# A change to a kernel

A Trainium2 kernel in Tile for eight cores. Each change is traced through the code before it is run; then its result is given, and at the end why.

## The inputs

From the reference program:

~~~python
D_MODEL = 1024
BATCH = 1
SEQ = 256
DEPTH = 2
SSD_HEADS = 16
SSD_HEAD_DIM = 64
SSD_WIDTH = SSD_HEADS * SSD_HEAD_DIM
SSD_GROUPS = 4
SSD_STATE = 128
CONV_K = 4
SSD_CHUNK = 128
CONV_DIM = SSD_WIDTH + 2 * SSD_GROUPS * SSD_STATE
ATT_HEADS = 16
ATT_HEAD_DIM = 64
ATT_WIDTH = ATT_HEADS * ATT_HEAD_DIM
ATT_BRANCHES = ((128, 1), (512, 4), (2048, 16))
BAND_BLOCK = 128
MIX_WIDTH = SSD_WIDTH + ATT_WIDTH
IN_PROJ = SSD_WIDTH + CONV_DIM + SSD_HEADS + 3 * ATT_WIDTH
D_FF = 2816
EPS = 1e-6
kernel_name = "hymba_ssd_dilated_macaron"
_drawn_inputs = setup_float32
def setup_float32(seed: int = 0) -> dict:
    key = jax.random.key(0)
    ks = jax.random.split(key, 24)
    f = jnp.float32
    def normal(k, shape, scale):
        return jax.random.normal(k, shape, f) * scale
    def gain(k, shape):
        return 1.0 + 0.02 * jax.random.normal(k, shape, f)
    dt = jnp.exp(jax.random.uniform(ks[10], (DEPTH, SSD_HEADS), f)
                 * (math.log(0.1) - math.log(0.001)) + math.log(0.001))
    return {
        "x": jax.random.normal(ks[0], (BATCH, SEQ, D_MODEL), f),
        "ffn1_norm": gain(ks[1], (DEPTH, D_MODEL)),
        "ffn1_w_gate": normal(ks[2], (DEPTH, D_MODEL, D_FF), D_MODEL ** -0.5),
        "ffn1_w_up": normal(ks[3], (DEPTH, D_MODEL, D_FF), D_MODEL ** -0.5),
        "ffn1_w_down": normal(ks[4], (DEPTH, D_FF, D_MODEL), D_FF ** -0.5),
        "mix_norm": gain(ks[5], (DEPTH, D_MODEL)),
        "w_in": normal(ks[6], (DEPTH, D_MODEL, IN_PROJ), D_MODEL ** -0.5),
        "conv_w": normal(ks[7], (DEPTH, CONV_K, CONV_DIM), CONV_K ** -0.5),
        "conv_b": normal(ks[8], (DEPTH, CONV_DIM), 0.02),
        "dt_bias": dt + jnp.log(-jnp.expm1(-dt)),
        "a_log": jnp.log(jax.random.uniform(ks[11], (DEPTH, SSD_HEADS), f, 1.0, 16.0)),
        "d_skip": gain(ks[12], (DEPTH, SSD_HEADS)),
        "ssd_norm": gain(ks[13], (DEPTH, SSD_WIDTH)),
        "q_norm": gain(ks[14], (DEPTH, ATT_HEAD_DIM)),
        "k_norm": gain(ks[15], (DEPTH, ATT_HEAD_DIM)),
        "w_out": normal(ks[16], (DEPTH, MIX_WIDTH, D_MODEL), MIX_WIDTH ** -0.5),
        "ffn2_norm": gain(ks[17], (DEPTH, D_MODEL)),
        "ffn2_w_gate": normal(ks[18], (DEPTH, D_MODEL, D_FF), D_MODEL ** -0.5),
        "ffn2_w_up": normal(ks[19], (DEPTH, D_MODEL, D_FF), D_MODEL ** -0.5),
        "ffn2_w_down": normal(ks[20], (DEPTH, D_FF, D_MODEL), D_FF ** -0.5),
    }
def setup_float32(seed=0):
    import zlib
    import numpy as np
    out = dict(_drawn_inputs(seed))
    spreads = {}
    factors = {'ffn1_norm': 3.906,
     'd_skip': 32.189,
     'ssd_norm': 12.201,
     'q_norm': 29.007,
     'k_norm': 28.73,
     'ffn2_norm': 5.934,
     'conv_b': 3.195,
     'a_log': 2.781}
    for name, (base, spread) in spreads.items():
        noise = np.random.default_rng([zlib.crc32(name.encode()), seed]).standard_normal(out[name].shape)
        drawn = base * np.exp(spread * noise) if base else spread * noise
        out[name] = __import__('jax').numpy.asarray(drawn.astype(out[name].dtype))
    for name, factor in factors.items():
        out[name] = (out[name] * factor).astype(out[name].dtype)
    return out
def setup_inputs():
    return {k: jnp.asarray(v).astype(jnp.bfloat16) for k, v in setup_float32(0).items()}
~~~

## The kernel

This version passes the check below.

~~~python
from concourse import mybir
import concourse.bass as bass
F32 = mybir.dt.float32
F16 = mybir.dt.float16
BF16 = mybir.dt.bfloat16
I32 = mybir.dt.int32
A = mybir.AluOpType
AF = mybir.ActivationFunctionType
AX = mybir.AxisListType.X
CORES = ("core_a", "core_b", "hbm")
EPS = 1e-6
LN2, LN3 = 0.6931471805599453, 1.0986122886681098
def input_shard_spec():
    return {
        "ffn1_w_gate": (None, None, CORES),
        "ffn1_w_up": (None, None, CORES),
        "ffn1_w_down": (None, CORES, None),
        "ffn2_w_gate": (None, None, CORES),
        "ffn2_w_up": (None, None, CORES),
        "ffn2_w_down": (None, CORES, None),
    }
def is_ap(x):
    return hasattr(x, "offset") and hasattr(x, "ap") and hasattr(x, "free_size")
def region(ap):
    dims = [(int(s), int(n)) for s, n in ap.ap]
    row = dims[0][0]
    off = int(ap.offset)
    if row <= 0:
        return ap.name, 0, 128, 0, 1 << 30
    scale = mybir.dt.size(ap.dtype)
    p0, f0 = divmod(off, row)
    ext = sum(s * (n - 1) for s, n in dims[1:])
    return ap.name, p0, p0 + dims[0][1], f0 * scale, (f0 + ext + 1) * scale
class Op:
    __slots__ = ("eng", "dur", "lat", "fn", "preds", "succs", "level", "start", "end", "bonus", "n", "at")
class Plan:
    def __init__(self):
        self.ops, self.touch, self.bonus, self.avail = [], {}, 0.0, {}
    def add(self, eng, dur, lat, fn, writes, reads):
        o = Op()
        o.eng, o.dur, o.lat, o.fn, o.bonus, o.n = eng, dur, lat, fn, self.bonus, len(self.ops)
        o.preds, o.succs, o.at = set(), [], 0.0
        for w, group in ((True, writes), (False, reads)):
            for ap in group:
                name, p0, p1, f0, f1 = region(ap)
                if name in self.avail:
                    o.at = max(o.at, self.avail[name])
                hist = self.touch.setdefault(name, [])
                for q, qw, a0, a1, b0, b1 in hist:
                    if q is not o and (w or qw) and a0 < p1 and p0 < a1 and b0 < f1 and f0 < b1:
                        o.preds.add(q)
                if w:
                    hist[:] = [e for e in hist if not (p0 <= e[2] and e[3] <= p1 and f0 <= e[4] and e[5] <= f1
                                                       and e[0] is not o)]
                hist.append((o, w, p0, p1, f0, f1))
        for q in o.preds:
            q.succs.append(o)
        self.ops.append(o)
        return o
    def schedule(self):
        for o in reversed(self.ops):
            o.level = o.dur + o.lat + max((s.level for s in o.succs), default=0.0)
        left = {o: len(o.preds) for o in self.ops}
        ready = {}
        free = {}
        for o in self.ops:
            if not left[o]:
                ready.setdefault(o.eng, []).append((o.at, o))
        order = []
        n = len(self.ops)
        while len(order) < n:
            best = None
            for e, lst in ready.items():
                if not lst:
                    continue
                f = free.get(e, 10.3)
                lo = min(max(f, r) for r, _ in lst)
                r, o = max(((r, o) for r, o in lst if max(f, r) <= lo + 0.12), key=lambda ro: (ro[1].level + ro[1].bonus, -ro[1].n))
                st = max(f, r)
                if best is None or st < best[0]:
                    best = (st, r, o, e)
            st, r, o, e = best
            ready[e].remove((r, o))
            o.start, o.end = st, st + o.dur
            free[e] = o.end
            order.append(o)
            for s in o.succs:
                left[s] -= 1
                if not left[s]:
                    t = max(max(q.end + (0.0 if q.eng == s.eng == "PE" else q.lat) for q in s.preds), s.at)
                    ready.setdefault(s.eng, []).append((t, s))
        order.sort(key=lambda o: (o.start, o.n))
        return order
class K:
    def __init__(self, tc, ins, outs):
        self.tc, self.nc, self.ins, self.outs = tc, tc.nc, ins, outs
        self.plan = Plan()
        self.tiles = {}
    def pe(self, *mms):
        nc = self.nc
        dur, writes, reads = 0.0, [], []
        for o, a, b, st, sp in mms:
            c = max(b.free_size(), 128) / 1950.0
            dur += c * 4 if b.dtype == F32 else c
            writes.append(o)
            reads += [a, b]
        def fn():
            for o, a, b, st, sp in mms:
                nc.tensor.matmul(o, a, b, start=st, stop=sp)
        self.plan.add("PE", dur, 0.2, fn, writes, reads)
    def rec(self, eng, method, args, kw):
        h = self.nc.vector if eng == "DVE" else self.nc.scalar
        writes, reads, n = [], [], 0
        for i, x in list(enumerate(args)) + list(kw.items()):
            if is_ap(x):
                (writes if i in (0, "out", "accum_out") else reads).append(x)
                n = max(n, x.free_size())
        if eng == "DVE":
            dur = 0.07 + 0.00104 * n
        else:
            dur = 0.095 + 0.00083 * n + (0.09 if "accum_out" in kw or is_ap(kw.get("bias")) else 0.0)
        self.plan.add(eng, dur, 0.14, lambda: getattr(h, method)(*args, **kw), writes, reads)
    def tt(self, out, in0, in1, op):
        self.rec("DVE", "tensor_tensor", (), dict(out=out, in0=in0, in1=in1, op=op))
    def ts(self, out, in0, s1, op0, s2=None, op1=None):
        kw = dict(out=out, in0=in0, scalar1=s1, scalar2=s2, op0=op0)
        if op1 is not None:
            kw["op1"] = op1
        self.rec("DVE", "tensor_scalar", (), kw)
    def stt(self, out, in0, scalar, in1, op0, op1):
        self.rec("DVE", "scalar_tensor_tensor", (), dict(out=out, in0=in0, scalar=scalar, in1=in1, op0=op0, op1=op1))
    def vcopy(self, out, in_):
        self.rec("DVE", "tensor_copy", (), dict(out=out, in_=in_))
    def red(self, out, in_, op, **kw):
        self.rec("DVE", "tensor_reduce", (), dict(out=out, in_=in_, axis=AX, op=op, **kw))
    def act(self, out, in_, func, **kw):
        self.rec("ACT", "activation", (out, in_, func), kw)
    def scopy(self, out, in_):
        self.rec("ACT", "copy", (out, in_), {})
    def send(self, dst, src, after, **kw):
        n = 0.2 if src.free_size() == 1 else 0.8
        def fn():
            s = self.cc.sems[self.nsem]
            self.nsem += 1
            inc = self.cc.remote_dma_broadcast_einops(dst, src, remote_sem=s, **kw)
            self.cc.wait_inc(s, inc, acquire=[after])
        self.plan.add("X", n, 0.95, fn, [after], [src])
    def st(self, name, shape, dt):
        if name not in self.tiles:
            self.tiles[name] = self.const.tile(shape, dt, name=name)
        return self.tiles[name]
    def wk(self, h, name, shape, dt):
        return self.st(f"{name}_h{h}", shape, dt)
    def rsqrt(self, h, x, scale, shape, tag):
        t = self.wk(h, tag + "t", shape, F32)
        self.act(t[:], x, AF.Ln, bias=self.eps[:], scale=float(scale))
        self.act(t[:], t[:], AF.Exp, scale=-0.5)
        return t
    def sigmoid(self, e, x, n):
        self.act(e, x, AF.Exp, scale=-1.0)
        self.act(e, e, AF.Ln, bias=self.one[0:n])
        self.act(e, e, AF.Exp, scale=-1.0)
    def loads(self):
        nc, ins, cp = self.nc, self.ins, self.const
        pid = nc.sync.partition_id()
        grp = nc.sync.snap(pid // 2)
        q = nc.sync
        clock = [9.9]
        hist = []
        limit = [3.0]
        def ld(out, in_, us, gate=True, late=False):
            if late:
                def fn():
                    q.dma_start(out=out, in_=in_)
                clock[0] += us
                o = self.plan.add("SP", 0.0, us + 2.0, fn, [out], [])
                o.at = max(o.at, clock[0] - us)
                return
            i, tot = len(hist), us
            while i and tot + hist[i - 1][1] <= limit[0]:
                i -= 1
                tot += hist[i][1]
            if gate and i:
                q.value_load(hist[i - 1][0])
            q.dma_start(out=out, in_=in_)
            clock[0] += us
            self.plan.avail[out.name] = clock[0] + 0.9
            if gate:
                hist.append(((out if len(out.shape) == 2 else out[:, 0])[0:1, 0:2].bitcast(I32), us))
        x = ins["x"]
        self.xin = []
        for h in range(2):
            t = cp.tile([128, 1024], BF16, name=f"xin{h}")
            ld(t[:], x[0, h * 128:(h + 1) * 128, :], 0.8, False)
            self.xin.append(t)
        self.nw = cp.tile([128, 3, 2, 8], BF16, name="nw")
        for i, n in enumerate(("ffn1_norm", "mix_norm", "ffn2_norm")):
            nc.scalar.dma_start(out=self.nw[:, i], in_=ins[n].rearrange("l (p k) -> p l k", k=8))
        self.plan.avail[self.nw.name] = 13.0
        self.wg, self.wu, self.wd, self.wm, self.wo = {}, {}, {}, {}, {}
        def ffn_w(key, l, f, late=False):
            if key == (1, 1):
                g, u, d = self.wg[0, 0], self.wu[0, 0], self.wd[0, 0]
            else:
                g = [cp.tile([128, 4, 352], BF16, name=f"wg{key}{a}") for a in range(2)]
                u = [cp.tile([128, 4, 352], BF16, name=f"wu{key}{a}") for a in range(2)]
                d = [cp.tile([128, 1024], BF16, name=f"wd{key}{a}") for a in range(3)]
            gs = ins[f + "_w_gate"][l].rearrange("(p k) n -> p k n", k=8)
            us = ins[f + "_w_up"][l].rearrange("(p k) n -> p k n", k=8)
            ds_ = ins[f + "_w_down"][l]
            for t, s in ((g, gs), (u, us)):
                for a in range(2):
                    ld(t[a][:], s[:, a * 4:a * 4 + 4], 1.1, late=late)
            for a, n in enumerate((128, 128, 96)):
                ld(d[a][0:n], ds_[a * 128:a * 128 + n], 0.75, late=late)
            self.wg[key], self.wu[key], self.wd[key] = g, u, d
        def mix_w(l):
            src = ins["w_in"][l].rearrange("(p k) n -> p k n", k=8)
            w = {}
            t = cp.tile([128, 8, 386], BF16, name=f"wqkv{l}")
            ld(t[:, :, 384:386], src[:, :, bass.ds(pid * 2 + 3072, 2)], 0.45, False)
            for j, o in enumerate((3088, 4112, 5136)):
                ld(t[:, :, j * 128:(j + 1) * 128], src[:, :, bass.ds(pid * 128 + o, 128)], 1.46)
            w["qkv"] = t
            for n, (o, r) in (("B", (2048, grp)), ("C", (2560, grp)), ("xs", (1024, pid))):
                t = cp.tile([128, 8, 128], BF16, name=f"w{n}{l}")
                ld(t[:], src[:, :, bass.ds(r * 128 + o, 128)], 1.46)
                w[n] = t
            t = cp.tile([128, 8, 128], BF16, name=f"wz{l}")
            ld(t[:], src[:, :, bass.ds(pid * 128, 128)], 1.46)
            w["z"] = t
            o = [cp.tile([128, 1024], BF16, name=f"wo{l}{a}") for a in range(2)]
            for a in (1, 0):
                ld(o[a][:], ins["w_out"][l, bass.ds(pid * 128 + 1024 * a, 128), :], 0.75)
            self.wm[l], self.wo[l] = w, o
        def small():
            g = nc.gpsimd
            pg = g.partition_id()
            gg = g.snap(pg // 2)
            self.cw = cp.tile([8, 3, 128], BF16, name="cw")
            self.cbi = cp.tile([2, 3, 128], BF16, name="cbi")
            self.nr = cp.tile([2, 3, 128], BF16, name="nr")
            self.sr = cp.tile([1, 3, 2, 2], BF16, name="sr")
            w4 = ins["conv_w"].rearrange("l k (s x) -> (l k) s x", s=4)
            b4 = ins["conv_b"].rearrange("l (s x) -> l s x", s=4)
            def sml(out, in_):
                g.dma_start(out=out, in_=in_)
                clock2[0] += 0.6
                self.plan.avail[out.name] = clock2[0]
            clock2 = [16.0]
            self.xo = cp.tile([16, 2, 1024], BF16, name="xo")
            sml(self.xo[:], x[0].rearrange("(h r) d -> r h d", h=2)[bass.ds(pg * 16, 16)])
            sml(self.cw[:, 0:2], w4[:, 2:4, bass.ds(gg * 128, 128)])
            sml(self.cw[:, 2], ins["conv_w"].rearrange("l k c -> (l k) c")[:, bass.ds(pg * 128, 128)])
            for i, n in enumerate(("dt_bias", "a_log", "d_skip")):
                sml(self.sr[:, i], ins[n][:, bass.ds(pg * 2, 2)].unsqueeze(0))
            sml(self.cbi[:, 0:2], b4[:, 2:4, bass.ds(gg * 128, 128)])
            sml(self.cbi[:, 2], ins["conv_b"][:, bass.ds(pg * 128, 128)])
            for i, n in enumerate(("q_norm", "k_norm")):
                sml(self.nr[:, i].rearrange("l (a e) -> l a e", a=2), ins[n][:, :].unsqueeze(1).to_broadcast([2, 2, 64]))
            sml(self.nr[:, 2], ins["ssd_norm"][:, bass.ds(pg * 128, 128)])
        ffn_w((0, 0), 0, "ffn1")
        self.small = small
        mix_w(0)
        limit[0] = 2.3
        ffn_w((0, 1), 0, "ffn2")
        ffn_w((1, 0), 1, "ffn1")
        mix_w(1)
        self.late = lambda: ffn_w((1, 1), 1, "ffn2", True)
    def consts(self):
        nc, cp = self.nc, self.const
        G = nc.gpsimd
        dist = cp.tile([128, 256], I32, name="dist")
        rows = cp.tile([128, 128], I32, name="rows")
        cols = cp.tile([128, 128], I32, name="cols")
        self.wrm = cp.tile([128, 128], BF16, name="wrm")
        self.eps = cp.tile([128, 1], F32, name="epst")
        self.one = cp.tile([128, 1], F32, name="onet")
        G.memset(self.eps[:], EPS)
        G.memset(self.one[:], 1.0)
        G.iota(dist[:], pattern=[[-1, 256]], base=128, channel_multiplier=1)
        G.memset(self.wrm[:], 1.0)
        self.small()
        G.iota(rows[:], pattern=[[0, 128]], base=0, channel_multiplier=1)
        G.iota(cols[:], pattern=[[1, 128]], base=0, channel_multiplier=0)
        self.onesD = cp.tile([128, 128], BF16, name="onesD")
        self.ones = cp.tile([128, 128], BF16, name="ones")
        G.memset(self.onesD[:], 1.0 / 1024)
        G.memset(self.ones[:], 1.0)
        self.qz, self.Xz, self.Stz, self.cbuf, self.kbuf, self.vbuf = [], [], [], [], [], []
        for i in range(2):
            self.cbuf.append(cp.tile([128, 3, 259], F16, name=f"cbuf{i}"))
            self.kbuf.append(cp.tile([128, 256], F16, name=f"kbuf{i}"))
            self.vbuf.append(cp.tile([128, 2, 384], F16, name=f"vbuf{i}"))
            self.qz.append(cp.tile([128, 2, 128], F16, name=f"qz{i}"))
            self.Xz.append(cp.tile([128, 384], F16, name=f"Xz{i}"))
            self.Stz.append(cp.tile([128, 384], F16, name=f"Stz{i}"))
            G.memset(self.cbuf[i][:, :, 0:3], 0.0)
            for t in (self.vbuf, self.qz, self.Xz, self.Stz):
                G.memset(t[i][:], 0.0)
        dg = dist[:, 128:256]
        self.idf = cp.tile([128, 128], F32, name="idf")
        self.idh = cp.tile([128, 128], F16, name="idh")
        self.idb = cp.tile([128, 128], BF16, name="idb")
        self.id1k = cp.tile([128, 128], F16, name="id1k")
        self.triu = cp.tile([128, 128], F32, name="triu")
        self.ts(self.idh[:], dg, 0.0, A.is_equal)
        self.vcopy(self.idb[:], self.idh[:])
        self.vcopy(self.idf[:], self.idh[:])
        self.ts(self.triu[:], dg, 0.0, A.is_le)
        self.ts(self.id1k[:], self.idh[:], 1024.0, A.mult)
        m = cp.tile([128, 256], I32, name="cm")
        m2 = cp.tile([128, 256], I32, name="cm2")
        m4 = cp.tile([128, 256], F32, name="cm4")
        m16 = cp.tile([128, 256], F32, name="cm16")
        c = cp.tile([128, 256], F32, name="cc")
        ts, tt = self.ts, self.tt
        ts(m[:], dist[:], 15, A.bitwise_and)
        ts(m16[:], m[:], 0.0, A.is_equal)
        self.sel = []
        for s in (0.5, 1.0):
            t = cp.tile([128, 16], F16, name=f"sel{len(self.sel)}")
            ts(t[:], m16[:, 128:144], s, A.mult)
            self.sel.append(t)
        self.pair = cp.tile([128, 128], F32, name="pair")
        tt(rows[:], rows[:], cols[:], A.bitwise_xor)
        ts(rows[:], rows[:], 111, A.bitwise_and)
        ts(self.pair[:], rows[:], 0.0, A.is_equal)
        ts(m2[:], dist[:], 3, A.bitwise_and)
        ts(m4[:], m2[:], 0.0, A.is_equal)
        tt(c[:], m4[:], m16[:], A.add)
        ts(m4[:], dist[:], 128.0, A.is_le)
        tt(c[:], c[:], m4[:], A.add)
        ts(m4[:], dist[:], 0.0, A.is_ge)
        tt(c[:], c[:], m4[:], A.mult)
        ts(m4[:], c[:], 2.0, A.is_equal, LN2 / 1024, A.mult)
        ts(m16[:], c[:], 3.0, A.is_equal, LN3 / 1024, A.mult)
        tt(m4[:], m4[:], m16[:], A.add)
        ts(m16[:], c[:], 0.0, A.is_equal, -65504.0, A.mult)
        self.amask = cp.tile([128, 256], F16, name="amask")
        tt(self.amask[:], m4[:], m16[:], A.add)
        self.nwf = cp.tile([128, 3, 2, 8], F32, name="nwf")
        self.vcopy(self.nwf[:], self.nw[:])
    def vec_setup(self):
        cp = self.const
        b = self.bank[1][1][:, 384:512]
        vt = cp.tile([128, 36], F32, name="vt")
        self.pe(*[(b[:, j * 8:j * 8 + 8], self.cw[:, j], self.idb[0:8, 0:8], True, True) for j in range(3)])
        self.pe(*[(b[:, 24 + 2 * j:26 + 2 * j], self.cbi[:, j], self.idb[0:2, 0:2], True, True) for j in range(3)],
                *[(b[:, 30 + 2 * j:32 + 2 * j], self.nr[:, j], self.idb[0:2, 0:2], True, True) for j in range(3)])
        self.vcopy(vt[:], b[:, 0:36])
        sm = cp.tile([128, 3, 2, 2], F32, name="sm")
        self.pe((b[:, 64:76], self.ones[0:1, :], self.sr[:].rearrange("o a b c -> o (a b c)"), True, True))
        self.vcopy(sm[:].rearrange("p a b c -> p (a b c)"), b[:, 64:76])
        self.vt, self.dgw, self.dgd, self.qkn, self.dtb, self.aneg = vt, {}, {}, {}, {}, {}
        def diag(out, col, i):
            if i % 2:
                self.act(out, self.idb[:], AF.Copy, scale=col)
            else:
                self.ts(out, self.idb[:], col, A.mult)
        for l in range(2):
            t = [cp.tile([128, 4, 128], BF16, name=f"dgw{l}{j}") for j in range(3)]
            for j in range(3):
                for k in range(4):
                    r = j * 8 + l * 4 + k
                    diag(t[j][:, k], vt[:, r:r + 1], k)
            self.dgw[l] = t
            dc = cp.tile([128, 1], F32, name=f"dc{l}")
            for a in range(2):
                self.vcopy(dc[a * 64:(a + 1) * 64], sm[a * 64:(a + 1) * 64, 2, l, a:a + 1])
            d = cp.tile([128, 128], BF16, name=f"dgd{l}")
            diag(d[:], dc[:], 0)
            self.dgd[l] = d
            q = cp.tile([128, 1], F32, name=f"qkn{l}")
            self.stt(q[:], vt[:, 30 + l:31 + l], 0.125, vt[:, 32 + l:33 + l], A.mult, A.mult)
            self.qkn[l] = q
            self.dtb[l] = sm[:, 0, l]
            a = cp.tile([128, 2], F32, name=f"an{l}")
            self.act(a[:], sm[:, 1, l], AF.Exp)
            self.ts(a[:], a[:], -1.0, A.mult)
            self.aneg[l] = a
        self.xres = []
        for h in range(2):
            p = b
            self.pe(*[(p[:, k * 16:(k + 1) * 16], self.xo[:, h, k::8], self.idb[0:16, 0:16], True, True) for k in range(8)])
            t = cp.tile([128, 128], F32, name=f"xres{h}")
            self.vcopy(t[:], p)
            self.xres.append(t)
    def first_norm(self, h):
        x = self.xin[h]
        sq = self.wk(h, "part", [128, 1024], F16)
        ss = self.wk(h, "fss", [128, 1], F32)
        self.act(sq[:], x[:], AF.Square, accum_out=ss[:])
        r = self.rsqrt(h, ss[:], 1.0 / 1024, [128, 1], "fr")
        dr = self.wk(h, "fdr", [128, 128], F16)
        self.ts(dr[:], self.idh[:], r[:], A.mult)
        H = self.hbuf[1][h]
        for b in range(2):
            p = self.bank[h][b]
            self.pe(*[(p[:, k * 128:(k + 1) * 128], x[:, b * 4 + k::8], dr[:], True, True) for k in range(4)])
            for kk in range(4):
                k = b * 4 + kk
                o, s, w = H[:, k * 128:(k + 1) * 128], p[:, kk * 128:(kk + 1) * 128], self.nwf[:, 0, 0, k:k + 1]
                if b:
                    self.act(o, s, AF.Copy, scale=w)
                else:
                    self.ts(o, s, w, A.mult)
        return lambda k: H[:, k * 128:(k + 1) * 128]
    def ffn(self, key, h, Hk):
        wg, wu, wd = self.wg[key], self.wu[key], self.wd[key]
        a = self.wk(h, "ffa", [128, 3, 128], F16)
        ms = [128, 128, 96]
        pg, pu, p0, p1 = self.bank[h]
        sil = self.wk(h, "sA", [128, 384], F32)
        gc = self.wk(h, "sB", [128, 384], F32)
        ex = self.wk(h, "sC", [128, 384], F32)
        def proj(p, w, mt):
            m = ms[mt]
            self.pe(*[(p[0:m, mt * 128:mt * 128 + 128], w[k // 4][:, k % 4, mt * 128:mt * 128 + m], Hk(k),
                       k == 0, k == 7) for k in range(8)])
        for mt in range(3):
            proj(pg, wg, mt)
        for mt in range(3):
            proj(pu, wu, mt)
        for lo, hi in ((0, 2), (2, 3)):
            m = ms[hi - 1]
            c = slice(lo * 128, hi * 128)
            self.ts(gc[0:m, c], pg[0:m, c], -40.0, A.max)
            self.sigmoid(ex[0:m, c], gc[0:m, c], m)
            self.tt(sil[0:m, c], ex[0:m, c], gc[0:m, c], A.mult)
            self.tt(a[0:m, lo:hi].rearrange("p a b -> p (a b)"), sil[0:m, c], pu[0:m, c], A.mult)
        for mt in range(3):
            m = ms[mt]
            for n, p in enumerate((p0, p1)):
                self.pe((p[:], a[0:m, mt], wd[mt][0:m, n * 512:(n + 1) * 512], mt == 0, mt == 2))
        part = self.wk(h, "part", [128, 1024], F16)
        self.evac(part, (p0, p1))
        return part
    def evac(self, part, pp):
        self.scopy(part[:, 0:512], pp[0][:])
        self.vcopy(part[:, 512:1024], pp[1][:])
    def mixer(self, l, h, H):
        wm, wo = self.wm[l], self.wo[l]
        Hk = lambda k: H[:, k::8]
        b0, b1, b2, b3 = self.bank[h]
        wk = lambda n, s, d: self.wk(h, n, s, d)
        small = [128, 2]
        pt = b1
        self.pe(*[(pt[:, 0:386], Hk(k), wm["qkv"][:, k], k == 0, k == 7) for k in range(8)])
        x, na, e, dt, adt = (wk(n, small, F32) for n in ("dx", "dna", "de", "ddt", "dadt"))
        self.tt(x[:], pt[:, 384:386], self.dtb[l], A.add)
        self.stt(na[:], x[:], -1.0, x[:], A.mult, A.min)
        self.act(e[:], na[:], AF.Exp)
        self.act(e[:], e[:], AF.Ln, bias=self.one[:])
        self.stt(dt[:], x[:], 0.0, e[:], A.max, A.add)
        self.tt(adt[:], dt[:], self.aneg[l][:], A.mult)
        cb = self.cbuf[l]
        vc, ex = wk("sB", [128, 384], F32), wk("sC", [128, 384], F32)
        sil = wk("csil", [128, 384], F16)
        for j, n in enumerate(("B", "C", "xs")):
            c = slice(j * 128, (j + 1) * 128)
            self.pe(*[(b0[:, c], wm[n][:, k], Hk(k), k == 0, k == 7) for k in range(8)])
            self.scopy(cb[:, j, 3 + h * 128:3 + (h + 1) * 128], b0[:, c])
            self.pe(*[(b2[:, c], self.dgw[l][j][:, k], cb[:, j, h * 128 + k:h * 128 + k + 128], k == 0, k == 3) for k in range(4)])
            self.ts(vc[:, c], b2[:, c], self.vt[:, 24 + 2 * j + l:25 + 2 * j + l], A.add, -40.0, A.max)
            if j:
                c = slice(0, 256) if j == 1 else c
                self.sigmoid(ex[:, c], vc[:, c], 128)
                self.tt(sil[:, c], ex[:, c], vc[:, c], A.mult)
        BT, CT, xsT = (sil[:, j * 128:(j + 1) * 128] for j in range(3))
        pz = b2[:, 384:512]
        self.pe(*[(pz, wm["z"][:, k], Hk(k), k == 0, k == 7) for k in range(8)])
        zc, ze, sz, szn = (wk(n, [128, 128], F32) for n in ("zc", "ze", "sz", "szn"))
        self.ts(zc[:], pz, -40.0, A.max)
        self.sigmoid(ze[:], zc[:], 128)
        self.tt(sz[:], ze[:], zc[:], A.mult)
        self.ts(szn[:], sz[:], self.vt[:, 34 + l:35 + l], A.mult)
        pac = b3[:, 0:256]
        self.pe((b0[:, 388:390], self.triu[:], adt[:], True, True))
        for a in range(2):
            self.pe((pac[:, a * 128:(a + 1) * 128], adt[:, a:a + 1].to_broadcast([128, 128]), self.triu[:], True, True))
        acs = wk("acs", small, F32)
        self.vcopy(acs[:], b0[:, 388:390])
        seg = wk("seg", [128, 2, 128], F32)
        for a in range(2):
            self.ts(seg[:, a], pac[:, a * 128:(a + 1) * 128], acs[:, a:a + 1], A.subtract, 0.0, A.min)
        dec, decm = wk("dec", [128, 2, 128], F16), wk("decm", [128, 2, 128], F16)
        self.act(dec[:], seg[:], AF.Exp)
        self.tt(decm[:], dec[:], self.triu[:].unsqueeze(1).to_broadcast([128, 2, 128]), A.mult)
        qsq, ss4, qh = wk("qsq", [128, 4, 64], F32), wk("ss4", [128, 4], F32), wk("qh", [128, 4, 64], F16)
        self.act(qsq[:].rearrange("p a e -> p (a e)"), pt[:, 0:256], AF.Square)
        self.red(ss4[:], qsq[:], A.add)
        r4 = self.rsqrt(h, ss4[:], 1.0 / 64, [128, 4], "r4")
        self.tt(qh[:], pt[:, 0:256].rearrange("p (a e) -> p a e", a=4), r4[:].unsqueeze(2).to_broadcast([128, 4, 64]), A.mult)
        pq = b3[:, 256:512]
        for a in range(2):
            self.pe((pq[:, a * 128:(a + 1) * 128], qh[:, 2 * a:2 * a + 2].rearrange("p a e -> p (a e)"), self.idh[:], True, True))
        qz, kT, vb = self.qz[h], self.kbuf[l], self.vbuf[l]
        for a in range(2):
            s = slice(a * 64, (a + 1) * 64)
            self.ts(qz[s, a], pq[s, 0:128], self.qkn[l][s], A.mult)
        self.scopy(kT[:, h * 128:(h + 1) * 128], pq[:, 128:256])
        self.scopy(vb[:, h].rearrange("p (a x) -> p a x", a=2)[:, :, 0:64], pt[:, 256:384].rearrange("p (a e) -> p a e", a=2))
        nb = h + 1
        nk = 128 * nb
        P, dr = wk("P", [128, 2, 256], F16), wk("dr", [128, 2, 128], F16)
        nm, den, rd = (wk(n, small, F32) for n in ("nm", "den", "rd"))
        for a in range(2):
            o = b0[:, a * nk:(a + 1) * nk]
            self.pe((o, self.id1k[:], self.amask[:, 256 - nk:256], True, False), (o, qz[:, a], kT[:, 0:nk], False, True))
        self.red(nm[:], b0[:, 0:2 * nk].rearrange("p (a k) -> p a k", a=2), A.max, negate=True)
        for a in range(2):
            self.act(P[:, a, 0:nk], b0[:, a * nk:(a + 1) * nk], AF.Exp, bias=nm[:, a:a + 1], accum_out=den[:, a:a + 1])
        self.rec("DVE", "reciprocal", (rd[:], den[:]), {})
        for a in range(2):
            self.ts(dr[:, a], self.idh[:], rd[:, a:a + 1], A.mult)
        pb = b2
        X = self.Xz[h]
        xv = lambda t: t[:].rearrange("p (a x) -> p a x", a=2)[:, :, 0:64]
        self.pe((pb[:, 0:128], BT, CT, True, True))
        M = wk("M", [128, 2, 128], F16)
        self.tt(M[:], decm[:], pb[:, 0:128].unsqueeze(1).to_broadcast([128, 2, 128]), A.mult)
        self.pe((pb[:, 128:256], xsT, self.idh[:], True, True))
        self.tt(xv(X), pb[:, 128:256].rearrange("p (a e) -> p a e", a=2), dt[:].unsqueeze(2).to_broadcast([128, 2, 64]), A.mult)
        py = b3[:, 0:128]
        if h == 1:
            ec, C2 = wk("ec", [128, 2, 128], F16), wk("C2", [128, 2, 128], F16)
            self.act(ec[:], pac.rearrange("p (a t) -> p a t", a=2), AF.Exp)
            self.tt(C2[:], ec[:], CT.unsqueeze(1).to_broadcast([128, 2, 128]), A.mult)
        seq = [(self.dgd[l][:], xsT)]
        if h == 1:
            seq += [(self.Stz[l][:, a * 128:(a + 1) * 128], C2[:, a]) for a in range(2)]
        seq += [(X[:, a * 128:(a + 1) * 128], M[:, a]) for a in range(2)]
        self.pe(*[(py, u, v, i == 0, i == len(seq) - 1) for i, (u, v) in enumerate(seq)])
        ys, yz, ysq = wk("ys", [128, 128], F16), wk("yz", [128, 128], F32), wk("ysq", [128, 128], BF16)
        self.tt(ys[:], py, szn[:], A.mult)
        self.tt(yz[:], py, sz[:], A.mult)
        self.act(ysq[:], yz[:], AF.Square)
        pss, ssy = b2[:, 256:257], wk("ssy", [128, 1], F32)
        self.pe((pss, ysq[:], self.ones[:, 0:1], True, True))
        self.vcopy(ssy[:], pss)
        self.send(self.rQ[h][:], ssy[:], self.rQ[h][:], rearrange="R (S t) d -> S (R t) d")
        if h == 0:
            self.pe((pb[:, 256:384], BT, self.idh[:], True, True))
            Bt, Xd = wk("Bt", [128, 128], F16), wk("Xd", [128, 2, 64], F16)
            self.scopy(Bt[:], pb[:, 256:384])
            self.tt(Xd[:], xv(X), decm[:, :, 127:128].to_broadcast([128, 2, 64]), A.mult)
            self.pe((pb[:, 384:512], Bt[:], Xd[:].rearrange("p a e -> p (a e)"), True, True))
            self.scopy(xv(self.Stz[l]), pb[:, 384:512].rearrange("p (a e) -> p a e", a=2))
        n2 = nb * 128
        PT = wk("PT", [128, 512], F16)
        for a in range(2):
            self.pe(*[(b0[:, a * n2 + b * 128:a * n2 + (b + 1) * 128], P[:, a, b * 128:(b + 1) * 128], dr[:, a], True, True)
                      for b in range(nb)])
        self.scopy(PT[:, 0:n2], b0[:, 0:n2])
        self.vcopy(PT[:, n2:2 * n2], b0[:, n2:2 * n2])
        pya = b3[:, 128:256]
        seq = [(a, b) for a in range(2) for b in range(nb)]
        self.pe(*[(pya, vb[:, b, a * 128:(a + 1) * 128], PT[:, (a * nb + b) * 128:(a * nb + b + 1) * 128],
                   i == 0, i == len(seq) - 1) for i, (a, b) in enumerate(seq)])
        ya = wk("ya", [128, 128], F16)
        self.scopy(ya[:], pya)
        parta, part = wk("part", [128, 1024], F16), wk("parts", [128, 1024], F16)
        for src, w, pp, out in ((ya, wo[1], (b0, b1), parta), (ys, wo[0], (b2, b3), part)):
            for n in range(2):
                self.pe((pp[n][:], src[:], w[:, n * 512:(n + 1) * 512], True, True))
            if src is ya:
                self.evac(out, pp)
                self.send(self.rA[h][:], parta[:], self.rA[h][:], rearrange="R (S t) d -> S (R t) d")
            else:
                self.evac(out, pp)
        self.send(self.rS[h][:], part[:], self.rS[h][:], rearrange="R (S t) d -> S (R t) d")
    def reduce_norm(self, s, h):
        b0, b1, b2, b3 = self.bank[h]
        l, w = divmod(s + 1, 3)
        p = b0[:, 0:128]
        wk = lambda n, s, d: self.wk(h, n, s, d)
        if s % 3 == 1:
            rA, rS = self.rA[h], self.rS[h]
            self.pe(*[(p[:, k * 16:(k + 1) * 16], rA[:, k:1024:8], self.sel[1][:], True, True) for k in range(8)])
            xr0 = self.xres[h]
            self.tt(xr0[:], xr0[:], p, A.add)
            self.pe((b1[:, 0:1], self.pair[:], self.rQ[h][:], True, True))
            ry = self.rsqrt(h, b1[:, 0:1], 1.0 / 256, [128, 1], "ry")
            sy = wk("sy", [128, 16], F16)
            self.ts(sy[:], self.sel[1][:], ry[:], A.mult)
            p = b1[:, 128:256]
            self.pe(*[(p[:, k * 16:(k + 1) * 16], rS[:, k:1024:8], sy[:], True, True) for k in range(8)])
        else:
            r = self.rbuf[s % 2][h]
            self.pe(*[(p[:, k * 16:(k + 1) * 16], r[:, k::8], self.sel[0][:], True, True) for k in range(8)])
        xr = self.xres[h]
        self.tt(xr[:], xr[:], p, A.add)
        sq = wk("nsq", [128, 128], BF16)
        self.act(sq[:], xr[:], AF.Square)
        xw = wk("nxw", [128, 8, 16], F32)
        self.tt(xw[:], xr[:].rearrange("p (k t) -> p k t", k=8), self.nwf[:, w, l, :].unsqueeze(2).to_broadcast([128, 8, 16]), A.mult)
        pm, ms = b1[:, 0:128], wk("nms", [128, 16], F32)
        self.pe((pm, self.onesD[:], sq[:], True, True))
        self.red(ms[:], pm.rearrange("p (k t) -> p t k", k=8), A.add)
        rr = self.rsqrt(h, ms[:], 1.0, [128, 16], "nr")
        hh = wk("nh", [128, 128], F16)
        hv = hh[:].rearrange("p (t k) -> p k t", k=8) if w == 1 else hh[:].rearrange("p (k t) -> p k t", k=8)
        self.tt(hv, xw[:], rr[:].unsqueeze(1).to_broadcast([128, 8, 16]), A.mult)
        H = self.hbuf[s % 2][h]
        self.send(H[:].rearrange("p (r f) -> p r f", r=8), hh[:], H[:], repeat="R p f -> S p R f")
        if w == 1:
            return H
        Hv = H[:].rearrange("p (r k t) -> p r k t", r=8, k=8)
        return lambda k: Hv[:, :, k, :]
    def final(self, h):
        b0, b1, b2, b3 = self.bank[h]
        xt = self.wm[h]["qkv"][0:16].rearrange("p a b -> p (a b)").bitcast(F32)[:, 0:1024]
        for n, p in enumerate((b0, b1)):
            self.pe(*[(p[0:16, kk * 128:(kk + 1) * 128], self.xres[h][:, (n * 4 + kk) * 16:(n * 4 + kk + 1) * 16], self.idf[:],
                       True, True) for kk in range(4)])
            self.vcopy(xt.rearrange("t (p k) -> t k p", k=8)[:, n * 4:(n + 1) * 4, :],
                       p[0:16, :].rearrange("t (k p) -> t k p", k=4))
        r = self.rbuf[1][h]
        y = self.wo[0][h][0:16]
        for n, p in enumerate((b2, b3)):
            c = slice(n * 512, (n + 1) * 512)
            self.pe((p[0:16, :], self.sel[0][:], r[:, c], True, True))
            self.tt(y[:, c], p[0:16, :], xt[:, c], A.add)
        f = self.fbuf[h]
        self.send(f[:], y, f[:], repeat="R t d -> S (R t) d")
        out = self.outs[0][0, h * 128:(h + 1) * 128, :]
        self.plan.add("SP", 0.1, 2.0, lambda: self.nc.sync.dma_start(out=out, in_=f[:]), [], [f[:]])
    def stage(self, s, h, Hk):
        self.plan.bonus = 5.0 if h == 0 else 0.0
        l, w = divmod(s, 3)
        if w == 1:
            self.mixer(l, h, Hk)
        else:
            part = self.ffn((l, w // 2), h, Hk)
            r = self.rbuf[s % 2][h]
            self.send(r[:], part[:], r[:], rearrange="R (S t) d -> S (R t) d")
        return self.reduce_norm(s, h) if s < 5 else self.final(h)
    def issue(self, order):
        nc = self.nc
        last = None
        spare = self.bank[0][0][:, 392:512]
        for _ in range(60):
            nc.tensor.matmul(spare, self.wrm[:], self.wrm[:, 0:120], start=True, stop=True)
        for o in order:
            if o.eng == "PE":
                if last is not None and o.start - last > 1.5:
                    for _ in range(int((o.start - last - 0.8) / 0.07)):
                        nc.tensor.matmul(spare, self.wrm[:], self.wrm[:, 0:120], start=True, stop=True)
                last = o.end
            o.fn()
    def run(self):
        tc, nc = self.tc, self.nc
        with tc.sbuf_pool(name="const", bufs=1) as self.const, tc.psum_pool(name="psum", bufs=1) as psum:
            cp = self.const
            self.bank = [[psum.tile([128, 512], F32, name=f"bank{h}{i}") for i in range(4)] for h in range(2)]
            t2 = lambda n, w, dt: [cp.tile([128, w], dt, name=f"{n}{h}") for h in range(2)]
            self.rbuf = [t2("rb0", 1024, F16), t2("rb1", 1024, F16)]
            self.hbuf = [t2("hb0", 1024, F16), t2("hb1", 1024, F16)]
            self.rA, self.rS, self.fbuf = t2("ra", 1024, F16), t2("rs", 1024, F16), t2("fb", 1024, BF16)
            self.rQ = t2("rq", 1, F32)
            E = mybir.EngineType
            with tc.manual_schedule(engines={E.SP, E.Activation, E.Pool}):
                self.loads()
                nc.scalar.preload_act_table_set("natural_log_exp_and_others")
                self.consts()
            shared = [t[:] for g in (self.rbuf + self.hbuf + [self.rA, self.rS, self.rQ, self.fbuf]) for t in g]
            with tc.collective(replica_groups=[list(range(8))], shared_outs=shared, sems=32) as self.cc:
                self.nsem = 0
                Hs = [self.first_norm(h) for h in range(2)]
                self.vec_setup()
                for s in range(6):
                    if s == 1:
                        self.late()
                    for h in range(2):
                        Hs[h] = self.stage(s, h, Hs[h])
                order = self.plan.schedule()
                for o in order:
                    if o.eng == "X":
                        print("planned send %.2f" % o.start)
                print("planned end", max(o.end for o in order), {e: sum(o.dur for o in order if o.eng == e) for e in ("PE", "ACT", "DVE", "X")})
                with tc.manual_schedule(engines={E.PE, E.Activation, E.DVE}):
                    self.issue(order)
def kernel(tc, ins, outs):
    K(tc, ins, outs).run()
~~~

## The check

Each version is built for the chip and then run in the instruction-level simulator with its race detector on. The run must end, and the outputs must be finite and agree with the reference within bounds. A version can fail by a data race, a semaphore race, a deadlock, NaN or inf, wrong values, a read of memory that it has not written, or a refusal by the build. The simulator fills memory that was never written with NaN and refuses most reads of bytes that still belong to an earlier tile. Tile gives a tile its slot at its first write; tiles of one tag take their slots in the order in which the code first writes them, while other ready work may be reordered; a deadlock over slots is found when the kernel is built. The race detector takes semaphore waits and drains, with what follows from them, as order. Queue order serves between TensorE's matmuls and transposes, except in the row-tile case below; on another engine it does not order a compute instruction's write after an earlier compute instruction's read, whatever the distance. It also counts as data races, when nothing orders them, two engines on one PSUM bank and 32-partition quadrant, reads included; two matmuls from different row tiles of one tiling mode into one bank and quadrant; and two Pool instructions in which different Q7 cores both read or both write the same 16 partitions, the cores being counted from each operand's start partition. A wait on an engine's compute instruction covers its earlier compute instructions. Most reads of SBUF or PSUM bytes last written under another tensor's name are refused, padding included.

## Change 1, to the kernel above

~~~diff
--- before.py
+++ after.py
@@ -1,3 +1,4 @@
+import random
 from concourse import mybir
 import concourse.bass as bass
 F32 = mybir.dt.float32
@@ -32,13 +33,13 @@
     ext = sum(s * (n - 1) for s, n in dims[1:])
     return ap.name, p0, p0 + dims[0][1], f0 * scale, (f0 + ext + 1) * scale
 class Op:
-    __slots__ = ("eng", "dur", "lat", "fn", "preds", "succs", "level", "start", "end", "bonus", "n", "at")
+    __slots__ = ("eng", "dur", "lat", "fn", "preds", "succs", "level", "start", "end", "key", "pri", "n", "at")
 class Plan:
     def __init__(self):
-        self.ops, self.touch, self.bonus, self.avail = [], {}, 0.0, {}
+        self.ops, self.touch, self.key, self.avail = [], {}, 0, {}
     def add(self, eng, dur, lat, fn, writes, reads):
         o = Op()
-        o.eng, o.dur, o.lat, o.fn, o.bonus, o.n = eng, dur, lat, fn, self.bonus, len(self.ops)
+        o.eng, o.dur, o.lat, o.fn, o.key, o.n = eng, dur, lat, fn, self.key, len(self.ops)
         o.preds, o.succs, o.at = set(), [], 0.0
         for w, group in ((True, writes), (False, reads)):
             for ap in group:
@@ -57,31 +58,51 @@
             q.succs.append(o)
         self.ops.append(o)
         return o
-    def schedule(self):
+    def finish(self):
         for o in reversed(self.ops):
             o.level = o.dur + o.lat + max((s.level for s in o.succs), default=0.0)
-        left = {o: len(o.preds) for o in self.ops}
-        ready = {}
-        free = {}
+        rng = random.Random(1)
+        keys = sorted({o.key for o in self.ops})
+        best = {k: 6.0 if k % 2 == 0 else 0.0 for k in keys}
+        span, order = self.schedule(best)
+        for i in range(400):
+            trial = dict(best)
+            for k in rng.sample(keys, rng.choice((1, 1, 2, 3))):
+                trial[k] += rng.gauss(0.0, 4.0)
+            s, o = self.schedule(trial)
+            if s <= span:
+                best, span, order = trial, s, o
+        return order
+    def schedule(self, bonus):
+        left, ready, free, start, order = {}, {}, {}, {}, []
         for o in self.ops:
+            o.pri = o.level + bonus[o.key]
+            left[o] = len(o.preds)
             if not left[o]:
                 ready.setdefault(o.eng, []).append((o.at, o))
-        order = []
         n = len(self.ops)
+        pick = {}
         while len(order) < n:
             best = None
             for e, lst in ready.items():
                 if not lst:
                     continue
-                f = free.get(e, 10.3)
-                lo = min(max(f, r) for r, _ in lst)
-                r, o = max(((r, o) for r, o in lst if max(f, r) <= lo + 0.12), key=lambda ro: (ro[1].level + ro[1].bonus, -ro[1].n))
-                st = max(f, r)
-                if best is None or st < best[0]:
-                    best = (st, r, o, e)
+                c = pick.get(e)
+                if c is None:
+                    f = free.get(e, 10.3)
+                    lo = max(f, min(r for r, _ in lst)) + 0.12
+                    c = None
+                    for ro in lst:
+                        if ro[0] <= lo and (c is None or ro[1].pri > c[1].pri):
+                            c = ro
+                    c = pick[e] = (max(f, c[0]), c[0], c[1], e)
+                if best is None or c[0] < best[0]:
+                    best = c
             st, r, o, e = best
             ready[e].remove((r, o))
+            pick[e] = None
             o.start, o.end = st, st + o.dur
+            start[o] = st
             free[e] = o.end
             order.append(o)
             for s in o.succs:
@@ -89,8 +110,9 @@
                 if not left[s]:
                     t = max(max(q.end + (0.0 if q.eng == s.eng == "PE" else q.lat) for q in s.preds), s.at)
                     ready.setdefault(s.eng, []).append((t, s))
-        order.sort(key=lambda o: (o.start, o.n))
-        return order
+                    pick[s.eng] = None
+        span = max(o.end for o in order)
+        return span, sorted(((start[o], o) for o in order), key=lambda x: (x[0], x[1].n))
 class K:
     def __init__(self, tc, ins, outs):
         self.tc, self.nc, self.ins, self.outs = tc, tc.nc, ins, outs
@@ -101,7 +123,7 @@
         dur, writes, reads = 0.0, [], []
         for o, a, b, st, sp in mms:
             c = max(b.free_size(), 128) / 1950.0
-            dur += c * 4 if b.dtype == F32 else c
+            dur += c * 3.5 if b.dtype == F32 else c
             writes.append(o)
             reads += [a, b]
         def fn():
@@ -116,7 +138,7 @@
                 (writes if i in (0, "out", "accum_out") else reads).append(x)
                 n = max(n, x.free_size())
         if eng == "DVE":
-            dur = 0.07 + 0.00104 * n
+            dur = 0.07 + 0.00104 * n + (0.06 if any(is_ap(kw.get(k)) and n > 64 for k in ("scalar1", "scalar2")) else 0.0)
         else:
             dur = 0.095 + 0.00083 * n + (0.09 if "accum_out" in kw or is_ap(kw.get("bias")) else 0.0)
         self.plan.add(eng, dur, 0.14, lambda: getattr(h, method)(*args, **kw), writes, reads)
@@ -168,6 +190,7 @@
         clock = [9.9]
         hist = []
         limit = [3.0]
+        slow = [1.08]
         def ld(out, in_, us, gate=True, late=False):
             if late:
                 def fn():
@@ -183,7 +206,7 @@
             if gate and i:
                 q.value_load(hist[i - 1][0])
             q.dma_start(out=out, in_=in_)
-            clock[0] += us
+            clock[0] += us * slow[0]
             self.plan.avail[out.name] = clock[0] + 0.9
             if gate:
                 hist.append(((out if len(out.shape) == 2 else out[:, 0])[0:1, 0:2].bitcast(I32), us))
@@ -263,6 +286,7 @@
         self.small = small
         mix_w(0)
         limit[0] = 2.3
+        slow[0] = 1.25
         ffn_w((0, 1), 0, "ffn2")
         ffn_w((1, 0), 1, "ffn1")
         mix_w(1)
@@ -536,13 +560,13 @@
         self.tt(ys[:], py, szn[:], A.mult)
         self.tt(yz[:], py, sz[:], A.mult)
         self.act(ysq[:], yz[:], AF.Square)
-        pss, ssy = b2[:, 256:257], wk("ssy", [128, 1], F32)
+        pss, ssy = b1[:, 400:401], wk("ssy", [128, 1], F32)
         self.pe((pss, ysq[:], self.ones[:, 0:1], True, True))
         self.vcopy(ssy[:], pss)
         self.send(self.rQ[h][:], ssy[:], self.rQ[h][:], rearrange="R (S t) d -> S (R t) d")
         if h == 0:
+            Bt, Xd = wk("Bt", [128, 128], F16), wk("Xd", [128, 2, 64], F16)
             self.pe((pb[:, 256:384], BT, self.idh[:], True, True))
-            Bt, Xd = wk("Bt", [128, 128], F16), wk("Xd", [128, 2, 64], F16)
             self.scopy(Bt[:], pb[:, 256:384])
             self.tt(Xd[:], xv(X), decm[:, :, 127:128].to_broadcast([128, 2, 64]), A.mult)
             self.pe((pb[:, 384:512], Bt[:], Xd[:].rearrange("p a e -> p (a e)"), True, True))
@@ -627,7 +651,7 @@
         out = self.outs[0][0, h * 128:(h + 1) * 128, :]
         self.plan.add("SP", 0.1, 2.0, lambda: self.nc.sync.dma_start(out=out, in_=f[:]), [], [f[:]])
     def stage(self, s, h, Hk):
-        self.plan.bonus = 5.0 if h == 0 else 0.0
+        self.plan.key = 2 * s + h + 2
         l, w = divmod(s, 3)
         if w == 1:
             self.mixer(l, h, Hk)
@@ -642,12 +666,12 @@
         spare = self.bank[0][0][:, 392:512]
         for _ in range(60):
             nc.tensor.matmul(spare, self.wrm[:], self.wrm[:, 0:120], start=True, stop=True)
-        for o in order:
+        for t, o in order:
             if o.eng == "PE":
-                if last is not None and o.start - last > 1.5:
-                    for _ in range(int((o.start - last - 0.8) / 0.07)):
+                if last is not None:
+                    for _ in range(int((t - last - 0.2) / 0.08)):
                         nc.tensor.matmul(spare, self.wrm[:], self.wrm[:, 0:120], start=True, stop=True)
-                last = o.end
+                last = t + o.dur
             o.fn()
     def run(self):
         tc, nc = self.tc, self.nc
@@ -674,11 +698,9 @@
                         self.late()
                     for h in range(2):
                         Hs[h] = self.stage(s, h, Hs[h])
-                order = self.plan.schedule()
-                for o in order:
-                    if o.eng == "X":
-                        print("planned send %.2f" % o.start)
-                print("planned end", max(o.end for o in order), {e: sum(o.dur for o in order if o.eng == e) for e in ("PE", "ACT", "DVE", "X")})
+                order = self.plan.finish()
+                print("planned end", max(t + o.dur for t, o in order), {e: sum(o.dur for _, o in order if o.eng == e) for e in ("PE", "ACT", "DVE", "X")})
+                print("planned X", [round(t, 1) for t, o in order if o.eng == "X"])
                 with tc.manual_schedule(engines={E.PE, E.Activation, E.DVE}):
                     self.issue(order)
 def kernel(tc, ins, outs):
~~~

### Trace

1. The hunks, in order.
- `import random`; `Op` trades `bonus` for `key` and `pri`; `Plan.key` starts at 0.
- `finish()` computes levels, then runs `schedule` 401 times with jittered bonuses per key and keeps the shortest span.
- `schedule(bonus)` caches one candidate per engine in `pick` and returns `(span, [(start, op)])`.
- Cost constants: 3.5 in place of 4 for F32 matmuls, 0.06 more for DVE pointer scalars, and `slow` on the load clock.
- Mixer: `pss` moves from `b2[:, 256:257]` to `b1[:, 400:401]`; the `Bt, Xd` line moves up one.
- `stage` sets `key = 2 * s + h + 2`.
- `issue` unpacks pairs and emits filler matmuls into `spare` (`bank[0][0][:, 392:512]`) for far shorter gaps.
- `run` calls `finish` and prints different lines.

2. Names and shapes of the new Python. Keys in use are 0 (consts, first norms, vec_setup) and 2 to 13. `keys` is a sorted list of 13, so `rng.sample` of at most 3 is legal. The late loads carry key 3, because stage 0 half 1 set it last; key 3 is in the set. `best` holds every key, so `bonus[o.key]` always resolves. Every consumer unpacks `(t, o)`. `o.start` is overwritten by each trial, but the `start` dict of that trial feeds its own list, so the kept order keeps its own times.

3. Is the `pick` cache ever stale? A candidate depends on `ready[e]` and `free[e]`. Both change when an op of `e` is taken (`pick[e] = None`), and the list grows only where `pick[s.eng] = None` follows. An emptied list is skipped by `if not lst`. The cache is sound, and `o.pri` is set for all ops before any use.

4. Is the sorted order still a legal program order? A successor becomes ready at `q.end + q.lat`, or at `q.end` for PE to PE, and `dur` is positive on PE. The zero-duration SP loads have `us + 2.0` latency. Thus each successor's start is strictly later than its predecessor's, so the sort by start never inverts a recorded dependence. Tile then derives the semaphores from the emitted order, so another legal order creates no missing wait.

5. Sends and semaphores. The count is 8 FFN parts, 12 mixer sends (rQ, rA, rS, two halves, two layers), 10 norm sends and 2 final sends: 32, equal to `sems=32`. Each send takes its own semaphore by `nsem`, in emission order, and one order is used in the code for all cores. Can a different order let a core overwrite a peer's buffer too early? Layer 1 `rQ/rA/rS` sends follow receipt of H from all peers, and each peer sent that H after its reduce read the old buffers. H of stage s is reused at s+2, behind receipt of parts that each peer could form only after reading it. These are data dependences, independent of the bonuses.

6. `pss` at `b1[:, 400:401]`. Bytes 1600 to 1604 of bank `[h][1]`. `pt` covers columns 0 to 385, so no data overlap. The matmul has start=True: the Trainium skill on PSUM says it clears the written bits of the whole bank, not the data. Is any accumulation in b1 open then? The eight `pt` matmuls are one `pe` call, emitted without interruption, and `pss` needs results that come much later. For h=1 the columns 384:512 serve `vec_setup`; the region history orders those reads before `pss`. Afterwards the `parta` projection writes all of b1; `region` finds the overlap with the `vcopy(ssy)` read and orders it after. Cross-engine access to one bank within the tensor is serialised by Tile.

7. Does any other group in b2 depend on the old position? `pb[:, 256:384]` for h=0 merely loses a predecessor. `Bt` and `Xd` are tiles whose creation precedes their writes either way.

8. Load constants. `slow` multiplies only `clock`; `hist` and `limit` still use `us`, so the `value_load` throttling is unchanged. `avail` is planning data; the real waits are Tile's.

9. Filler matmuls. They are not in the plan, so nothing records that they overwrite columns 392 to 511 of `bank[0][0]`. Before, a gap above 1.5 was needed; now `int((t - last - 0.2) / 0.08)` gives 1 at a gap of 0.28. Negative values make empty ranges. Written bits: all groups in that bank live inside one `pe` call, so a filler between calls cannot cut one. Which live data sits in 392:512? FFN `pg` ends at 384, conv at 384, `acs` at 388:390, scores and PT for h=0 at 256. Three uses fill the whole bank: the first norm, the `parta` projection, and `final(0)`.

10. First norm, h=0, by the plan's numbers. Bank00 is written about 14.7 to 15.0, bank01 to about 15.25, half 1 follows to about 15.8 with little gap. The read of columns 384:512 starts near 16.0. The next PE op is the gate projection, which reads all eight H blocks and therefore starts after that read; vec_setup's first PE op reads `cw`, marked available only from 17.8. No filler lands between.

11. `parta`, h=0. b0 and b1 are written (0.26 each), and b2/b3 too if `ys` is ready. `scopy` of b0 is ready 0.2 after b0's end. If b1 follows b0 directly, a filler harms only if a PE gap of at least 0.28 comes after b1's end while the scopy has not started: ACT must stay busy more than 0.34 beyond readiness. ACT ops last 0.1 to 0.5, and half 0 starts with bonus 6. This needs ACT to stay busy that long at the wrong moment plus an idle PE; the result would be finite wrong values (128s). The printed lines do not fix the chosen bonuses, so it stays possible, not shown.

12. `final(0)`. After b0, the b1 transposes cost about 0.92. If they follow b0 directly, a filler harms only if DVE leaves the 512-wide copy unstarted for over a microsecond while PE idles. DVE waits on ACT inside each sigmoid chain, which leaves it slots for that copy.

13. Weighing. Scheduling, semaphores and the moved `pss` close in the code; the recorded overlap of `b1[:, 400:401]` with the later full write of b1 closes the riskiest new tracked access. The residual danger is the untracked `spare` write in steps 11 and 12, which would appear as F but needs a narrow coincidence. The forecast is a pass.

Verdict before the run: it passes the check (chance of passing: 80 in 100).

### Result

The version produced NaN or inf.

~~~text
concourse.bass_interp.WorkerFailure: Worker process crashed during simulation: 1 (exit code 1), 2 (exit code 1), 3 (exit code 1), 4 (exit code 1), 5 (exit code 1), 6 (exit code 1), 7 (exit code 1), 8 (exit code 1)
Worker 1 raised bass_rust.NonfiniteError: the PE array's copy of I-717's weights has 360 nonfinite elements, 2.197265625%
(The other workers' errors are in this exception's `raised`, and on stderr.)
~~~

## Trying a fix

Worker 1's message counts 360 nonfinite weights, 2.197265625% of 128 × 128. All eight workers crashed. The numbers fit three rows of the fp16 tile `a`, the weights of the FFN down projection, at 120 tokens. `spare` has 120 columns, 392 to 511. A filler there leaves 128, which `first_norm(0)` takes as block 3; times a gain near 3.906 that is about 500, so gate and up come near 177 and a few products pass 65504. So likely the shorter filler threshold in `issue` placed a filler before that block's read. Step 10 overlooked that half 1's gate projection need not await half 0's read. `parta` and `final(0)` share the slip. Every bank is filled somewhere, so fillers must pause from each `spare` write to its last read.

~~~diff
--- before.py
+++ after.py
@@ -45,4 +45,6 @@
             for ap in group:
                 name, p0, p1, f0, f1 = region(ap)
+                if name == self.spare[0] and f0 < self.spare[4] and self.spare[3] < f1:
+                    self.live[o] = not w
                 if name in self.avail:
                     o.at = max(o.at, self.avail[name])
@@ -667,7 +669,12 @@
         for _ in range(60):
             nc.tensor.matmul(spare, self.wrm[:], self.wrm[:, 0:120], start=True, stop=True)
+        busy, held = set(), False
+        for t, o in reversed(order):
+            held = self.plan.live.get(o, held)
+            if held:
+                busy.add(o)
         for t, o in order:
             if o.eng == "PE":
-                if last is not None:
+                if last is not None and o not in busy:
                     for _ in range(int((t - last - 0.2) / 0.08)):
                         nc.tensor.matmul(spare, self.wrm[:], self.wrm[:, 0:120], start=True, stop=True)
@@ -679,4 +686,5 @@
             cp = self.const
             self.bank = [[psum.tile([128, 512], F32, name=f"bank{h}{i}") for i in range(4)] for h in range(2)]
+            self.plan.spare, self.plan.live = region(self.bank[0][0][:, 392:512]), {}
             t2 = lambda n, w, dt: [cp.tile([128, w], dt, name=f"{n}{h}") for h in range(2)]
             self.rbuf = [t2("rb0", 1024, F16), t2("rb1", 1024, F16)]
~~~

The backward pass marks every operation whose next toucher of columns 392 to 511 is a read, so no filler precedes it. First norm, `parta` and `final(0)` are all covered, and each write covers all the columns read from `spare`. `plan.spare` and `plan.live` are set before the first `add`. Fillers are only removed, and the planned order is unchanged. The remaining risk is a second fault in the reordered plan or the moved `pss`, hidden until now. A pass is likely. Chance of passing: 85 in 100.

The patched version passed the check.

The pass bears out that a filler overwrote `spare` while a planned read was still due; the patched version was not run on a chip. It does not show which filler did it, nor whether `parta` or `final(0)` was ever hit. The patch cures the fault. It gives up only the fillers between a `spare` write and its last planned read; the plan search and `pss` stay. The code shows no other place to mend.

## Why change 1 failed

Rule, from the code: between a planned write of columns and the issue of their last planned reader, `issue` must not write those columns. Tile orders accesses as emitted and cannot restore the intent. Before the change, only the demand for a gap above 1.5 protected these columns; nothing recorded the overwrite. A chip would be harmed too: the same instructions replace the activations in PSUM (not run).

The trace in hindsight. Step 10 went wrong: "The next PE op is the gate projection, which reads all eight H blocks and therefore starts after that read". That holds for half 0's gate only. Half 1's gate reads `self.hbuf[1][1]`.

Step 10 assumed that half 0 goes first. Yet all of `first_norm` has key 0, so the bonus cannot separate the halves; among operations ready together `level` decides, and the code does not show that it favours half 0: half 0's keys in `kbuf` feed half 1's longer attention (`nk = 128 * nb`), so both halves' paths run through that attention. If half 1's reads win DVE, its gate likely follows a PE pause of about one microsecond: no filler under the old 1.5, about ten now. The chosen order is not printed.

Step 11's "finite wrong values (128s)" speaks of `parta` alone; from the first norm the same 128s reach the first FFN, whose `F16` tile `a` they can overflow. The hazards of steps 11 and 12 are possible by the code, and no run shows either; the patched version guards both with `busy`. Step 13 was wrong to confine the residual danger to steps 11 and 12: it left out the first norm.

To carry over. When a change adds unplanned writes, moves them or makes them more frequent, list every planned write and read of their target columns, and check each PE operation, the other half's included, that can be issued between them. Carry the filler value through the narrow dtypes downstream before calling the damage finite.
